# A change to a kernel

A Trainium2 kernel in raw Bass. Each change is traced through the code before it is run; then its result is given, and at the end why.

## The inputs

From the reference program:

~~~python
D_MODEL = 2048
BATCH = 1
SEQ = 256
DEPTH = 1
DEC_BATCH = 8
DEC_SEQ = 1
PAST_LEN = 2048
PAGE_SIZE = 128
A_HEADS = 12
A_HD = 64
A_W = A_HEADS * A_HD
BRANCHES = ((128, 1), (512, 4), (2048, 16))
MAX_WIN = max(w for w, _ in BRANCHES)
A_SCALE = A_HD ** -0.5
NUM_BUCKETS = 32
MAX_DISTANCE = MAX_WIN
POOL_WINDOWS = (2, 4, 8, 16)
POOL_G = len(POOL_WINDOWS)
POOL_W = D_MODEL - A_W
POOL_C = POOL_W // POOL_G
POOL_HIST = max(POOL_WINDOWS) - 1
IN_W = 3 * A_W + POOL_W
N_MEM = 256
X_HEADS = 4
X_HD = 128
X_W = X_HEADS * X_HD
X_SCALE = X_HD ** -0.5
N_GROUPS = 4
E_PER_GROUP = 8
N_EXPERTS = N_GROUPS * E_PER_GROUP
TOP_K = 2
D_EXPERT = 512
MOE_BLOCK = 128
EPS = 1e-6
kernel_name = "hymba_dilated_pool_hmoe_step"
~~~

The reference program's inputs, by name, type and shape:

~~~text
x_prompt: float32 [1, 256, 2048]
x_sample: float32 [8, 1, 2048]
cache_win_k: float32 [1, 8, 2048, 12, 64]
cache_win_v: float32 [1, 8, 2048, 12, 64]
state_pool: float32 [1, 8, 15, 1280]
cache_mem_k: float32 [1, 8, 256, 4, 128]
cache_mem_v: float32 [1, 8, 256, 4, 128]
mem_prompt: float32 [1, 256, 2048]
rel_bias: float32 [32, 12]
norm_mix_g: float32 [1, 2048]
w_in: float32 [1, 2048, 3584]
q_norm_g: float32 [1, 64]
k_norm_g: float32 [1, 64]
pool_w: float32 [1, 4, 320, 320]
pool_scale: float32 [1, 1280]
w_out: float32 [1, 2048, 2048]
norm_cross_g: float32 [1, 2048]
norm_mem_g: float32 [1, 2048]
w_cq: float32 [1, 2048, 512]
w_ck: float32 [1, 2048, 512]
w_cv: float32 [1, 2048, 512]
cq_norm_g: float32 [1, 128]
ck_norm_g: float32 [1, 128]
w_co: float32 [1, 512, 2048]
norm_ffn_g: float32 [1, 2048]
w_rg: float32 [1, 2048, 4]
b_rg: float32 [1, 4]
w_re: float32 [1, 2048, 32]
b_re: float32 [1, 32]
w_e_gate: float32 [1, 32, 2048, 512]
w_e_up: float32 [1, 32, 2048, 512]
w_e_down: float32 [1, 32, 512, 2048]
~~~

## The kernel

This version passes the check below. Parts that the changes do not touch are left out, as marked.

~~~python
from contextlib import ExitStack
import math
import numpy as np
import concourse.bass as bass
from concourse import mybir
F32 = mybir.dt.float32
I32 = mybir.dt.int32
U32 = mybir.dt.uint32
ALU = mybir.AluOpType
ACT = mybir.ActivationFunctionType
AX = mybir.AxisListType
P = 128
D = 2048
KT = D // P
SEQ = 256
PT = SEQ // P
NB = 8
TOK = SEQ + NB
TC = SEQ + 32
H, HD = 12, 64
AW = H * HD
# ... lines 22 to 27 left out
WB = 2048
NM = 256
XH, XD = 4, 128
XW = XH * XD
# ... lines 32 to 47 left out
def bias_columns(dist):
    dist = np.asarray(dist)
    out = np.zeros((NBUCKET + 1, len(dist)), np.float32)
    for c, d in enumerate(dist):
# ... lines 52 to 70 left out
def constants():
# ... lines 72 to 85 left out
    full = np.zeros((PG, SEQ, SEQ), np.float32)
    for g, w in enumerate(POOL_WINDOWS):
        for t in range(SEQ):
# ... lines 89 to 95 left out
    for g, w in enumerate(POOL_WINDOWS):
# ... lines 97 to 99 left out
    for i in range(4):
        for h in range(H):
            part("mask")[32 * i + h, h * HD:(h + 1) * HD] = 1.0
        for h in range(XH):
# ... lines 104 to 108 left out
def hybrid_decoder_layer(nc, a):
    with ExitStack() as ctx:
        def sem(name):
            return ctx.enter_context(nc.semaphore(name))
        def sb(name, shape, dt=F32):
            return ctx.enter_context(nc.sbuf_tensor(name, shape, dt))
        bias_dram = nc.dram_tensor("bias_rows", (H, 384), F32, kind="Internal").ap()
        xn_dram = nc.dram_tensor("moe_in", (4 * TOK, D // 4), F32, kind="Internal").ap()
        TABLE = 2 * P * -(-(NBLK + 1) * BLK // (2 * P))
        table = nc.dram_tensor("moe_table", (TABLE, 4), U32, kind="Internal").ap()
        ys_dram = nc.dram_tensor("moe_out", (NBLK * BLK, D), F32, kind="Internal").ap()
        ring = sb("ring", [P, 3, 8192])
# ... lines 121 to 128 stand in the diff
        s_in = sb("s_in", [P, 3, 2, P])
        psm = sb("psm", [P, 2, NDEC])
        moec = sb("moec", [P, 2 * NE + 3 + OVB + 12])
        quarters = sb("quarters", [P, 3, 4], U32)
        row_i = sb("row_i", [P, 1], U32)
        zero_i = sb("zero_i", [P, TABLE // P * 4], U32)
        poolsc = sb("poolsc", [P, 2, PG, NB])
        sel = sb("sel", [P, 4])
        gT = sb("gT", [P, 4, KT])
        gqk = sb("gqk", [P, 2, HD])
        gxx = sb("gxx", [P, 2, XD])
        psc = sb("psc", [P, PW // P])
        st = sb("st", [P, 152])
        slot_i = sb("slot_i", [P, 2, 3], U32)
        gates = sb("gates", [P, 2, 3])
        ov_i = sb("ov_i", [1, OVB + 1], I32)
        slot2 = ring[:, 2, :]
        mixT = slot2[:, 0:KT * TC].rearrange("p (k t) -> p k t", k=KT)
        hmT = slot2[:, 0:KT * NM].rearrange("p (k t) -> p k t", k=KT)
        AFTER_MIX = KT * TC
# ... lines 149 to 155 stand in the diff
        hankel = qkt_flat
        ohp = qkt_flat[:, 0:384]
        ohs = qkt_flat[:, 384:384 + NDEC]
        brow = qkt_flat[:, 768:768 + 384]
        sq = qkt_flat[:, 1536:1536 + 2 * AW]
        zf = z[:].rearrange("p t n -> p (t n)")
        CK, CV, IN0 = 0, 1, 2
        POOLW = IN0 + NCH
        WOUT = POOLW + 1
        CQ, CO = WOUT + 4, WOUT + 5
        pslot = ring[:, POOLW % 2, :]
# ... lines 167 to 174 left out
        h_flat = hT[:].rearrange("p k t -> p (k t)")
        kbuf, vbuf = ([r[:, lo:lo + 3 * AW].rearrange("p (t n) -> p t n", t=3) for r, lo in rs]
                      for rs in (((slot2, 0), (slot2, 3 * AW)), ((h_flat, 0), (h_flat, 3 * AW), (qkt_flat, 0))))
        norm_dump = h_flat[:, 0:D]
        mask = after_mix[:, 0:AW]
        masked = after_mix[:, AW:2 * AW]
        memr = zf[:, 0:2 * D].rearrange("p (t n) -> p t n", t=2)
        msq = zf[:, 2 * D:2 * D + XW]
        mk = z[:, 2, IN_W - 4 * XW:IN_W - 2 * XW].rearrange("p (t n) -> p t n", t=2)
        mv = z[:, 2, IN_W - 2 * XW:IN_W].rearrange("p (t n) -> p t n", t=2)
        xq = zf[:, 0:3 * XW].rearrange("p (t n) -> p t n", t=3)
        xqT = zf[:, 1536:1536 + XH * SEQ].rearrange("p (h t) -> p h t", h=XH)
        xsq = zf[:, 2560:2560 + XW]
        oT = slot2[:, 0:XH * TC].rearrange("p (h t) -> p h t", h=XH)
        xprb = slot2[:, 1152:2176].rearrange("p (b j) -> p b j", b=2)
# ... lines 190 to 195 stand in the diff
        M0 = 3 * D
        ffn_dump = zf[:, M0 + 900:M0 + 900 + D]
        wr = zf[:, M0:M0 + KT * 36].rearrange("p (k n) -> p k n", k=KT)
        b36 = zf[0:36, M0 + 576:M0 + 577]
        LT = zf[0:36, M0 + 580:M0 + 580 + TOK]
        rt = zf[:, M0 + 900:M0 + 900 + 1600]
        xe = zf[:, M0 + 2560:M0 + 3072]
        XT = zf[:, M0 + 3072:M0 + 3584].rearrange("p (j s) -> p j s", j=4)
# ... lines 204 to 210 stand in the diff
        w_landed = [sem("w_landed0"), sem("w_landed1")]
        v_filled, v_freed = sem("v_filled"), sem("v_freed")
        a_filled, a_freed = sem("a_filled"), sem("a_freed")
# ... lines 214 to 220 stand in the diff
        keys_stored, rows_stored, stored = sem("keys_stored"), sem("rows_stored"), sem("stored")
        copied = sem("copied")
        biased, exped, probs_ready = sem("biased"), sem("exped"), sem("probs_ready")
        poolc_landed, state_landed = sem("poolc_landed"), sem("state_landed")
        key_landed = [sem(f"key_landed{i}") for i in range(2)]
        val_landed = [sem(f"val_landed{i}") for i in range(3)]
        xkv_landed = [sem(f"xkv_landed{i}") for i in range(XKVB)]
        keys_used, vals_used = sem("keys_used"), sem("vals_used")
        s_biased, s_exped, s_probs = sem("s_biased"), sem("s_exped"), sem("s_probs")
        mask_landed = sem("mask_landed")
        mem_landed = [sem("mem_landed0"), sem("mem_landed1")]
        mem_stored, mv_landed = sem("mem_stored"), sem("mv_landed")
        router_landed = sem("router_landed")
        xn_ready, exp_in, exp_out = sem("xn_ready"), sem("exp_in"), sem("exp_out")
        pairs_ready, over_cols_ready = sem("pairs_ready"), sem("over_cols_ready")
        slots_ready, scattered = sem("slots_ready"), sem("scattered")
# ... lines 237 to 242 stand in the diff
        y_ready, y_stored = sem("y_ready"), sem("y_stored")
        y_gathered = [sem(f"y_gathered{i}") for i in range(6)]
        x_final = sem("x_final")
        cdr = a["const"]
        def cc(name, p=P):
            lo, hi = CONST_AT[name]
            return cdr[0:p, lo:hi]
        def wk(i):
            return ring[:, i % 2, :].rearrange("p (k n) -> p k n", k=KT)
# ... lines 252 to 257 left out
        FLIPS = H * SEQ // 512
        A_MEM = 4
        A_QKT = A_MEM + 2 * NCH + 6
        A_ATT = A_QKT + 2 * H
        A_SEL = A_ATT + 2 + 10 + 2 + 1
        A_DEC = A_ATT + 2 + 20 + 2
        A_XQT = A_DEC + 2 + 2
        V_MK = 2 + 8 + 1
        V_PRE = V_MK + 1 + 12
        QUERIES = {4: (0, 1, 2), 5: (3, 4, 5), 6: (6, 7)}
        V_QUERY = {4: 2 * 2, 5: 2 * 5, 6: 2 * 8}
        V_IN = V_PRE + NCH + FLIPS + 2 * NB
        V_WOUT = V_IN + 2 + H + 4 + 12
        V_CQ = V_WOUT + 12 + 1
        V_XP = V_CQ + XH
# ... lines 273 to 278 stand in the diff
            elif i < POOLW:
                n = i - IN0
                eng.wait_ge(v_filled, V_PRE + n + 1 + (FLIPS if n > 1 else 0) + V_QUERY.get(n, 0))
            elif i == POOLW:
                eng.wait_ge(a_filled, A_DEC - 1)
            elif i < CQ:
                eng.wait_ge(v_filled, V_WOUT - 12 + 3 * (i - WOUT + 1))
            else:
                eng.wait_ge(v_filled, {CQ: V_CQ, CO: V_CO}[i])
# ... lines 288 to 297 left out
        def _(sp):
            def big(i):
                if i >= 2:
                    piece_used(sp, i - 2)
                done = w_landed[i % 2]
                if IN0 <= i < POOLW:
                    n = i - IN0
                    src = a["w_in"][0][:, 512 * n:512 * n + 512].rearrange("(p k) n -> p k n", k=KT)
# ... lines 306 to 314 left out
                elif WOUT <= i < CQ:
                    n = i - WOUT
                    src = a["w_out"][0][:, 512 * n:512 * n + 512].rearrange("(k p) n -> p k n", p=P)
                elif i < CO:
                    w = {CK: "w_ck", CV: "w_cv", CQ: "w_cq"}[i]
                    src = a[w][0].rearrange("(p k) n -> p k n", k=KT)
                else:
                    src = a["w_co"][0].rearrange("(k p) n -> p k n", p=P)
                    sp.dma_start(ring[:, i % 2, :].rearrange("p (k n) -> p k n", k=XH), src).then_inc(done, 16)
                    return
                sp.dma_start(wk(i), src).then_inc(done, 16)
            for t in range(2):
                sp.dma_start(memr[:, t], a["mem_prompt"][0, P * t:P * t + P]).then_inc(mem_landed[t], 16)
            for dst, src in ((ident[:], cc("ident")), (rb[0:NBUCKET], a["rel_bias"]),
# ... lines 329 to 331 left out
                sp.dma_start(dst, src).then_inc(const_landed, 16)
            sp.wait_ge(zeros_ready, 1)
            for i in range(4):
                sp.dma_start(rbs[0:NBUCKET, i, 0:H], a["rel_bias"]).then_inc(const_landed, 16)
            for i, g in enumerate(("norm_mix_g", "norm_mem_g", "norm_cross_g", "norm_ffn_g")):
                sp.dma_start(gT[:, i, :], a[g][0].rearrange("(p k) -> p k", k=KT)).then_inc(const_landed, 16)
            for i, g in enumerate(("q_norm_g", "k_norm_g")):
                sp.dma_start(gqk[:, i, :], a[g].to_broadcast([P, HD])).then_inc(const_landed, 16)
            for i, g in enumerate(("cq_norm_g", "ck_norm_g")):
# ... lines 341 to 344 left out
            sp.dma_start(x3[:, 0:2, :], a["x_prompt"][0].rearrange("(t p) n -> p t n", p=P)).then_inc(x_landed, 16)
            sp.wait_ge(zeros_ready, 2)
            sp.dma_start(x3[0:NB, 2, :], a["x_sample"][:, 0]).then_inc(x_landed, 16)
            big(1)
            sp.wait_ge(v_freed, 2)
            sp.dma_start(bias_dram[:, :], brow[0:H, :]).then_inc(brow_stored, 16)
            sp.wait_ge(brow_stored, 16)
            sp.dma_start(hankel.rearrange("p (h j) -> p h j", h=H),
                         bass.AP(tensor=bias_dram.tensor, offset=0, ap=[[1, P], [384, H], [1, SEQ]]))\
# ... lines 354 to 361 left out
            for dst, src in ((a["win_k_prompt"][0, 0].rearrange("(t p) h e -> p t (h e)", p=P), z[:, 0:2, AW:2 * AW]),
                             (a["win_k_sample"][0, :, WB - 1].rearrange("b h e -> b (h e)"), z[0:NB, 2, AW:2 * AW])):
                sp.dma_start(dst, src).then_inc(keys_stored, 16)
            for i in range(IN0 + 6, POOLW + 1):
                big(i)
            piece_used(sp, POOLW - 2)
            sp.dma_start(state[0:NB * HIST, :], a["state_pool"][0].rearrange("b s n -> (b s) n")).then_inc(state_landed, 16)
            sp.wait_ge(a_freed, A_MEM + 2 * NCH)
            sp.wait_ge(v_freed, V_IN)
            for dst, src in ((a["win_v_prompt"][0, 0].rearrange("(t p) h e -> p t (h e)", p=P), z[:, 0:2, 2 * AW:3 * AW]),
# ... lines 372 to 374 left out
                sp.dma_start(dst, src).then_inc(rows_stored, 16)
            sp.wait_ge(keys_stored, 2 * 16)
            sp.wait_ge(a_freed, A_QKT)
            sp.dma_start(poolc, cc("pool")).then_inc(poolc_landed, 16)
            sp.wait_ge(rows_stored, 4 * 16)
            for i in range(WOUT, CO + 1):
                big(i)
                if i == WOUT + 2:
                    sp.wait_ge(mem_stored, 2 * 16)
                    sp.dma_start(mv, a["mem_v_prompt"][0, 0].rearrange("(t p) h e -> p t (h e)", p=P)).then_inc(mv_landed, 16)
                    for w, lo, n in (("w_rg", 0, NG), ("w_re", NG, NE)):
# ... lines 386 to 418 stand in the diff
            n_over = sp.value_load(ov_i[0:1, OVB:OVB + 1], min_val=0, max_val=OVB)
            with sp.If(n_over > 0):
                with sp.Fori(NE, NBLK) as i:
                    expert_weights(i, sp.value_load(ov_i[0:1, bass.ds(i - NE, 1)], min_val=0, max_val=NE - 1))
            for t in range(3):
                sp.wait_ge(x_final, t + 1)
                if t < 2:
                    sp.dma_start(a["y_prompt"][0, t * P:(t + 1) * P, :], x3[:, t, :]).then_inc(stored, 16)
                else:
                    sp.dma_start(a["y_sample"][:, 0], x3[0:NB, 2, :]).then_inc(stored, 16)
# ... lines 429 to 434 left out
        def _(pool):
            pool.wait_ge(zeros_ready, 3)
            pool.dma_start(table.rearrange("(p r) c -> p (r c)", p=P), zero_i[:]).then_inc(table_zeroed, 16)
            def cache_copy(i):
                b, kv = i // 2, i % 2
                src = a[("cache_win_k", "cache_win_v")[kv]][0, b, 1:WB].rearrange("s h e -> (s h e)")
                dst = a[("win_k_sample", "win_v_sample")[kv]][0, b, 0:WB - 1].rearrange("s h e -> (s h e)")
                pool.dma_start(dst.rearrange("(p f) -> p f", p=96), src.rearrange("(p f) -> p f", p=96)).then_inc(copied, 16)
            for i in range(5):
                piece_used(pool, CK + i)
# ... lines 445 to 461 left out
            piece_used(pool, POOLW - 1)
            pool.wait_ge(a_freed, A_MEM + 2 * NCH)
            for b in range(NB):
                if b == 2:
                    for i in range(7, 9):
                        cache_copy(i)
                    pool.wait_ge(biased, H)
                    pool.dma_start(mask, cc("mask")).then_inc(mask_landed, 16)
                    pool.wait_ge(a_freed, A_ATT)
# ... lines 471 to 473 left out
            pool.dma_start(a["pool_sample"][0, :, 0:HIST - 1], a["state_pool"][0, :, 1:HIST]).then_inc(copied, 16)
            pool.wait_ge(a_freed, A_DEC)
            pool.dma_start(xmask, cc("xmask")).then_inc(mask_landed, 16)
            for i in range(9, 11):
                cache_copy(i)
            piece_used(pool, WOUT)
            for j in range(2 * NB):
# ... lines 481 to 487 stand in the diff
                        pool.wait_ge(keys_used, NB + j - XKVB + 1)
                    else:
                        pool.wait_ge(vals_used, j - XKVB + 1)
# ... lines 491 to 499 stand in the diff
                for t in range(3):
                    n = P if t < 2 else NB
# ... lines 502 to 508 stand in the diff
                        pool.dma_start(row_i[32 * c:32 * c + 32, :], table[block, c:c + 1]).then_inc(row_i_landed, 16)
            def block_rows(i):
                if not isinstance(i, int):
                    pool.wait_ge(xt_filled, i)
                pool.wait_ge(row_i_landed, 64 * (i + 1))
                pool.nop().then_inc(block_known, 1)
                pool.indirect_dma_start(xe, None, xn_dram[:, :], bass.IndirectOffsetOnAxis(ap=row_i[:, 0:1], axis=0))\
                    .then_inc(xe_landed, 16)
                pool.wait_ge(xe_landed, 16 * (i + 1))
                load_rows_of(slice(BLK, 2 * BLK) if isinstance(i, int) else bass.ds((i + 1) * BLK, BLK))
            def gather_results(blocks):
                pool.wait_ge(y_stored, 64 * blocks)
                pool.wait_ge(dn_used, blocks)
                for t in range(3):
                    for s in range(2):
                        n = P if t < 2 else NB
                        j = 2 * t + s
                        pool.indirect_dma_start(ring[0:n, j // 4, (j % 4) * D:(j % 4 + 1) * D], None,
                                                ys_dram[0:BLK * blocks, :],
                                                bass.IndirectOffsetOnAxis(ap=slot_i[0:n, s, t:t + 1], axis=0))\
# ... lines 529 to 541 left out
        def _(pe):
            nv = na = nd = 0
            mm = nc.tensor.matmul
# ... lines 545 to 550 left out
            def abank():
                nonlocal na
                if na >= 4:
                    pe.wait_ge(a_freed, na - 3)
                na += 1
                return AB[(na - 1) % 4]
            def all_emptied():
                pe.wait_ge(v_freed, nv)
                pe.wait_ge(a_freed, na)
            def norm_turn(rows, first, end):
# ... lines 561 to 563 left out
                for t in range(first, end):
                    cols = rows[:, t, :].rearrange("p (m k) -> p k m", k=KT)
                    for j in range(4):
                        bk = vbank()
                        for k in range(4):
                            last = mm(bk[:, P * k:P * k + P], cols[:, 4 * j + k, :], dg[:, t, :], start=True, stop=True)
                        last.then_inc(v_filled, 1)
            def project(xT, w, nk, tile, bk, filled):
                for k in range(nk):
                    last = mm(bk[:, :], xT[:, k, tile * P:tile * P + P], w[:, k, :], start=(k == 0), stop=(k == nk - 1))
                last.then_inc(filled, 1)
            def project_sample(xT, w, nk, bk, filled):
                for k in range(nk):
                    for c in range(4):
                        last = mm(bk[32 * c:32 * c + 32, 0:P], xT[:, k, SEQ:TC], w[:, k, P * c:P * c + P],
# ... lines 579 to 583 left out
            mm(bk[0:H, 0:384], rb[0:33], ohp[0:33, :], start=True, stop=True).then_inc(v_filled, 1)
            bk = vbank()
            mm(bk[:, 0:NDEC], rbs[0:33].rearrange("p i h -> p (i h)"), ohs[0:33, :], start=True, stop=True)\
# ... lines 587 to 589 left out
            for i in (CK, CV):
                piece_landed(pe, i)
                project(hmT, wk(i), KT, 0, abank(), a_filled)
                project(hmT, wk(i), KT, 1, vbank(), v_filled)
            norm_turn(x3, 0, 3)
# ... lines 595 to 603 left out
            def query_row(rows, lo, n, b):
                bk = vbank()
                mm(bk[:, 0:n], ident[:, b:b + 1].to_broadcast([P, P]), rows[:, 2, lo:lo + n], start=True, stop=True)\
                    .then_inc(v_filled, 1)
            for n in range(NCH):
# ... lines 609 to 618 left out
                project(hT, wk(i), KT, 0, abank(), a_filled)
                next_query()
                project_sample(hT, wk(i), KT, abank(), a_filled)
                next_query()
                project(hT, wk(i), KT, 1, vbank(), v_filled)
                next_query()
                if n == 1:
                    pe.wait_ge(bias_landed, 16)
                    for f in range(FLIPS):
                        mm(vbank()[:, :], flip, hankel[:, 512 * f:512 * f + 512], start=True, stop=True)\
                            .then_inc(v_filled, 1)
            def turn_scores(tiles, offs, base):
                pe.wait_ge(keys_used, NB * (base + 1))
                for hf in range(2):
                    bk = vbank()
                    for t, n in enumerate(tiles):
                        last = nc.tensor.transpose(bk[:, offs[t]:offs[t] + n], s_in[0:n, t, hf, :], ident[0:n, 0:n])
                    last.then_inc(v_filled, 1)
            def turn_probs(tiles, offs, base):
                for hf in range(2):
                    pe.wait_ge(s_probs, 2 * base + hf + 1)
                    bk = abank()
                    for t, n in enumerate(tiles):
# ... lines 642 to 645 left out
            for s in range(2):
                for pair in range(0, H // 2, 2):
# ... lines 648 to 668 left out
            def score_win(h):
                r = slice(64 * (h % 2), 64 * (h % 2) + 64)
                bk = vbank()
                mm(bk[:, 0:P], qkT[r, 0, h // 2, 0:P], qkT[r, 1, h // 2, 0:P], start=True, stop=True)
                mm(bk[:, P:3 * P], qkT[r, 0, h // 2, P:SEQ], qkT[r, 1, h // 2, :], start=True, stop=True)\
# ... lines 674 to 680 left out
            def value_win(h):
                pe.wait_ge(a_freed, turned[h])
# ... lines 683 to 685 left out
                mm(bk[r, 0:SEQ], z[:, 0, v], prT[:, h % 2, 0:SEQ], start=True, stop=False)
                mm(bk[r, P:SEQ], z[:, 1, v], prT[:, h % 2, SEQ:3 * P], start=False, stop=True).then_inc(a_filled, 1)
            attend(H, score_win, turn_win, value_win)
            def pool_channels(c):
                bk = abank()
                parts = [(c // 2, (c % 2) * P, P, 0)] if c < 8 else [(2 * (c - 8) + o, 2 * P, 64, 64 * o) for o in range(2)]
                for g, lo, n, r in parts:
# ... lines 693 to 695 left out
                    mm(bk[o, 0:SEQ], z[:, 0, u], poolA[:, g, :], start=True, stop=False)
                    mm(bk[o, P:SEQ], z[:, 1, u], poolB[:, g, :], start=False, stop=True)
                    mm(bk[o, SEQ:TOK], state[0:NB * HIST, us], poolsc[0:NB * HIST, 0, g, :], start=True, stop=False)
                    last = mm(bk[o, SEQ:TOK], z[0:NB, 2, u], poolsc[0:NB, 1, g, :], start=False, stop=True)
                last.then_inc(a_filled, 1)
            def pool_map(kt):
                bk = abank()
                lo = kt * P
                while lo < kt * P + P:
# ... lines 705 to 708 left out
                    for c in range(3):
# ... lines 710 to 714 left out
                        last = mm(bk[o, 0:TOK], w, x, start=(c == 0), stop=(c == 2))
                    lo += n
                last.then_inc(a_filled, 1)
            def values_of(b, tiles, widths, buf, banks):
                i, hf = b % 4, b // 4
                for bk, (lo, n) in zip(banks, widths):
                    for t, k in enumerate(tiles):
                        last = mm(bk[32 * i:32 * i + 32, 0:n], s_in[0:k, t, hf, 32 * i:32 * i + 32],
# ... lines 723 to 727 left out
            def own_heads(masked_rows, ktiles):
                pe.wait_ge(v_freed, nv)
                bk = abank()
                for k in range(ktiles):
                    last = mm(bk[:, 4 * k:4 * k + 4], masked_rows[:, P * k:P * k + P], sel[:], start=True, stop=True)
# ... lines 733 to 741 left out
            pe.wait_ge(a_freed, A_ATT + 2)
            for b in range(NB):
# ... lines 744 to 750 left out
                if b == 3:
                    pe.wait_ge(a_freed, na)
# ... lines 753 to 755 left out
                if b == 3:
                    own_heads(masked, H // 2)
            own_heads(masked, H // 2)
            all_emptied()
            for i in range(WOUT, WOUT + 4):
                piece_landed(pe, i)
                project(mixT, wk(i), KT, 0, vbank(), v_filled)
                project(mixT, wk(i), KT, 1, vbank(), v_filled)
                project_sample(mixT, wk(i), KT, vbank(), v_filled)
            norm_turn(x3, 0, 3)
            all_emptied()
            piece_landed(pe, CQ)
            project(hT, wk(CQ), KT, 0, abank(), a_filled)
            project_sample(hT, wk(CQ), KT, abank(), a_filled)
            project(hT, wk(CQ), KT, 1, vbank(), v_filled)
# ... lines 771 to 779 left out
            def score_mem(h):
                bk = vbank()
                for t in range(2):
                    last = mm(bk[:, NM * t:NM * t + NM], xqT[:, h, P * t:P * t + P], mkT[:, h, :], start=True, stop=True)
                last.then_inc(v_filled, 1)
            def turn_mem(h):
                bk = abank()
                for m in range(2):
                    for t in range(2):
                        last = nc.tensor.transpose(bk[:, SEQ * m + P * t:SEQ * m + P * t + P],
                                                   xprb[:, h % 2, NM * t + P * m:NM * t + P * m + P], ident[:])
                last.then_inc(a_filled, 1)
                turned[h] = na
            def value_mem(h):
                if h == 0:
                    pe.wait_ge(mv_landed, 16)
                pe.wait_ge(a_freed, turned[h])
                bk = abank()
                for m in range(2):
                    last = mm(bk[:, 0:SEQ], mv[:, m, XD * h:XD * h + XD], xprT[:, h % 2, SEQ * m:SEQ * m + SEQ],
                              start=(m == 0), stop=(m == 1))
                last.then_inc(a_filled, 1)
            attend(XH, score_mem, turn_mem, value_mem)
            pe.wait_ge(a_freed, na)
            piece_landed(pe, CO)
            wo = ring[:, CO % 2, :].rearrange("p (k n) -> p k n", k=XH)
            for n in range(4):
                for t in range(2):
                    project(oT, wo[:, :, 512 * n:512 * n + 512], XH, t, vbank(), v_filled)
                    query_row(xq, 0, XW, 2 * n + t)
            turn_scores((P, P), (0, P), 1)
            norm_turn(x3, 0, 2)
            turn_probs((P, P), (0, P), 1)
            pe.wait_ge(a_freed, na)
            for b in range(NB):
# ... lines 815 to 818 left out
                if b % 4 == 3:
                    own_heads(xmasked, XH)
            all_emptied()
            for n in range(4):
                project_sample(oT, wo[:, :, 512 * n:512 * n + 512], XH, vbank(), v_filled)
            norm_turn(x3, 2, 3)
# ... lines 825 to 827 left out
            for k in range(KT):
                last = mm(bk[0:36, 0:TOK], wr[:, k, :], hT[:, k, 0:TOK], start=(k == 0), stop=(k == KT - 1))
# ... lines 830 to 839 left out
            mm(bk[:, 0:128], ones, before, start=True, stop=False)
            mm(bk[:, 0:96], tri[:], pairs, start=False, stop=True).then_inc(v_filled, 1)
            pe.wait_ge(over_cols_ready, 1)
            bk = vbank()
            mm(bk[:, 0:NE], ones[0:NE, :], rt[0:NE, 224:256], start=True, stop=True).then_inc(v_filled, 1)
            all_emptied()
            def expert(i):
                first = isinstance(i, int) and i == 0
                pe.wait_ge(xe_landed, 16 * (i + 1))
                if not first:
                    pe.wait_ge(xt_ready, i)
                for j in range(4):
                    last = nc.tensor.transpose(pb[0][:, P * j:P * j + P], xe[:, P * j:P * j + P], ident[:])
                last.then_inc(xt_filled, 1)
                pe.wait_ge(xt_ready, i + 1)
                if not first:
                    pe.wait_ge(hid_ready, i)
# ... lines 857 to 867 stand in the diff
                    pe.wait_ge(hidT_ready, i)
                nc.tensor.transpose(pb[2][:, 0:P], hid, ident[:]).then_inc(hidT_filled, 1)
                pe.wait_ge(hidT_ready, i + 1)
                if not first:
                    pe.wait_ge(y_ready, i)
                w = [slot2[:, D * f:D * f + D] for f in range(4)]
                if first:
                    pe.wait_ge(dn_landed, 16)
                elif isinstance(i, int):
                    pe.wait_ge(dn1_landed, 2 * 16)
                    w = [down1[f // 2][:, f % 2] for f in range(4)]
                else:
                    pe.wait_ge(dn_landed, 16 * i)
                for f in range(4):
                    for c in range(4):
                        last = mm(pb[3][32 * c:32 * c + 32, :], aT[:, 32 * f:32 * f + 32], w[f][:, 512 * c:512 * c + 512],
                                  start=(f == 0), stop=(f == 3))
                last.then_inc(dn_used, 1)
# ... lines 886 to 894 left out
        def _(act):
            na = nroot = nsq = 0
# ... lines 897 to 901 left out
            def freed(ins):
                ins.then_inc(a_freed, 1)
            def norm_squares(rows, tiles, dump, col, landed=()):
                nonlocal nroot, nsq
                for t in range(tiles):
                    if t:
                        act.wait_ge(squared, nsq)
                    if landed:
                        act.wait_ge(landed[t], 16)
                    nsq += 1
                    nc.scalar.activation(dump, rows[:, t, :], ACT.Square, accum_out=st[:, col + t:col + t + 1])\
                        .then_inc(squared, 1)
                roots(st[:, col + 3:col + 3 + tiles], st[:, col + 6:col + 6 + tiles])
            def roots(src, dst):
# ... lines 916 to 918 left out
                nc.scalar.activation(dst, src, ACT.Sqrt).then_inc(root_ready, 1)
            def head_squares(rows, t, n, width, dump, heads):
                nonlocal nsq
                nsq += 1
                nc.scalar.activation(dump[0:n, 0:width], rows[0:n, t, 0:width], ACT.Square).then_inc(squared, 1)
# ... lines 924 to 930 left out
            act.wait_ge(squared, nsq)
            norm_squares(x3, 3, norm_dump, 0)
            freed(nc.scalar.copy(mk[:, 0, :], filled()[:, :]))
            act.wait_ge(a_freed, na)
            act.wait_ge(v_freed, V_MK)
            for t in range(2):
                if t:
                    act.wait_ge(mk_normed, t)
                head_squares(mk, t, P, XW, msq, XH)
            freed(nc.scalar.copy(mv[:, 0, :], filled()[:, :]))
            for pair in range(2):
                freed(nc.scalar.copy(mkT[:, 2 * pair:2 * pair + 2, :].rearrange("p j t -> p (j t)"), filled()[:, :]))
            for n in range(NCH):
                if n == 3:
                    act.wait_ge(a_freed, na)
                    act.wait_ge(v_freed, V_PRE + 3 + FLIPS)
                    for t in range(3):
                        if t:
                            act.wait_ge(qk_normed, t)
                        head_squares(z, t, P if t < 2 else NB, 2 * AW, sq, 2 * H)
# ... lines 951 to 954 left out
            for s in range(2):
                for pair in range(0, H // 2, 2):
                    freed(nc.scalar.copy(qkT[:, s, pair:pair + 2, :].rearrange("p j t -> p (j t)"), filled()[:, :]))
# ... lines 958 to 964 left out
            def attend(nh, parts, probs, turn, value):
                nonlocal heads_done
                for s in range(nh + 2):
                    if s < nh:
# ... lines 969 to 971 left out
                        for j, (lo, hi) in enumerate(parts):
# ... lines 973 to 980 left out
            def value_win(h):
                r = slice(64 * (h % 2), 64 * (h % 2) + 64)
                freed(nc.scalar.copy(mixT[r, h // 2, 0:SEQ], filled()[r, 0:SEQ]))
            attend(H, ((0, P), (P, 3 * P)), prb, lambda h: freed(nc.scalar.copy(prT[:, h % 2, :], filled()[:, 0:384])),
# ... lines 985 to 989 left out
            def probs_back(tiles):
                for hf in range(2):
                    bk = filled()
                    for t, n in enumerate(tiles):
                        last = nc.scalar.copy(s_in[0:n, t, hf, :], bk[0:n, P * t:P * t + P])
                    freed(last)
            def sample_out(dst, kts, hf):
                bk = filled()
                freed(nc.scalar.copy(dst[:, 0:kts, SEQ + 4 * hf:SEQ + 4 * hf + 4],
                                     bk[:, 0:4 * kts].rearrange("p (k b) -> p k b", b=4)))
            probs_back(DEC_ROWS)
            for c in range(10):
                pool_channels(c)
            for kt in range(10):
                pool_map(kt)
                if kt == 1:
                    sample_out(mixT, H // 2, 0)
# ... lines 1007 to 1016 stand in the diff
                chunk_squares(n, range(3))
            roots(st[:, 3:6], st[:, 6:9])
            freed(nc.scalar.copy(xq[:, 0, :], filled()[:, :]))
            sample_rows(xq, filled(), 0)
            act.wait_ge(a_freed, na)
            for done, t in enumerate((0, 2, 1)):
                if done:
# ... lines 1024 to 1026 left out
                head_squares(xq, t, P if t < 2 else NB, XW, xsq, XH)
# ... lines 1028 to 1030 left out
            attend(XH, ((0, NM), (NM, 2 * NM)), xprb, lambda h: freed(nc.scalar.copy(xprT[:, h % 2, :], filled()[:, :])),
                   lambda h: freed(nc.scalar.copy(oT[:, h, 0:SEQ], filled()[:, 0:SEQ])))
            for n in range(4):
                act.wait_ge(v_freed, V_XP + 4 * n + 3)
                chunk_squares(n, range(2))
            sample_exps(1, NM)
            roots(st[:, 3:5], st[:, 6:8])
            probs_back((P, P))
            for hf in range(2):
                sample_out(oT, XH, hf)
            for n in range(4):
# ... lines 1042 to 1047 stand in the diff
            nc.scalar.activation(rt[:, 1312:1315], rt[:, 1312:1315], ACT.Exp).then_inc(exp_out, 1)
            def expert(i):
                first = isinstance(i, int)
                act.wait_ge(gu_used[1], i + 1)
                nc.scalar.activation(ge, pb[1][:, 0:P], ACT.Exp, scale=-1.0).then_inc(gate_exp, 1)
                act.wait_ge(hidT_filled, i + 1)
                nc.scalar.copy(aT, pb[2][:, 0:P]).then_inc(hidT_ready, 1)
                act.wait_ge(dn_used, i + 1)
                if not first:
                    act.wait_ge(y_stored, 64 * i)
                nc.scalar.copy(yo, pb[3][:, :]).then_inc(y_ready, 1)
                act.wait_ge(y_ready, i + 1)
                rows = ys_dram[0:BLK] if first else ys_dram[bass.ds(i * BLK, BLK)]
# ... lines 1061 to 1070 left out
        def _(dve):
            nv = nseq = nroot = nsq = 0
# ... lines 1073 to 1089 left out
            def norm_scales(first, end, col=0, chunks=1):
                nonlocal nsq
                nsq += (end - first) * chunks
                dve.wait_ge(squared, nsq)
                if chunks > 1:
                    link(V.tensor_reduce(st[:, first:end], st[:, 12 + 4 * first:12 + 4 * end].rearrange("p (t n) -> p t n", n=4),
                                         AX.X, ALU.add))
                mean_root(*(st[:, col + c + first:col + c + end] for c in (0, 3, 6, 9)), D)
                for t in range(first, end):
                    last = V.tensor_scalar(dg[:, t, :], ident[:], st[:, col + 9 + t:col + 10 + t], None, ALU.mult)
                last.then_inc(diag_ready, 1)
            def norm_rows(first, end, gain, dst):
                for t in range(first, end):
                    for j in range(4):
                        n = P if t < 2 else 32
                        src = filled()[:, :].rearrange("p (k m) -> p k m", k=4)[:, :, 0:n]
                        V.tensor_tensor(dst[:, 4 * j:4 * j + 4, P * t:P * t + n], src,
                                        gT[:, gain, 4 * j:4 * j + 4].unsqueeze(2).to_broadcast([P, 4, n]), ALU.mult)\
                            .then_inc(v_freed, 1)
            def head_norm(rows, t, n, heads, width, squares, gain, done):
                nonlocal nsq
                nsq += 1
                dve.wait_ge(squared, nsq)
# ... lines 1113 to 1117 left out
                gs = [gain[0:n, g, :].unsqueeze(1) for g in (range(2) if heads == 2 * H else done[1])]
                per = heads // len(gs)
                for i, g in enumerate(gs):
# ... lines 1121 to 1123 left out
            def sample_scores(buf, b, tiles, widths, heads_of, width):
                hf, i = b // 4, b % 4
                rows = buf[b % len(buf)]
                for (lo, n) in widths:
                    src = rows[:, :, lo:lo + n]
                    V.tensor_tensor(src, src, filled()[:, 0:n].unsqueeze(1).to_broadcast([P, tiles, n]), ALU.mult)\
# ... lines 1130 to 1151 left out
            V.memset(x3[:, 2, :], 0.0).then_inc(zeros_ready, 1)
# ... lines 1153 to 1159 left out
            V.tensor_copy(brow[0:H, :], filled()[0:H, 0:384]).then_inc(v_freed, 1)
# ... lines 1161 to 1166 left out
            assert nv == V_MK
            dve.wait_ge(v_freed, nv)
            for t in range(2):
                head_norm(mk, t, P, XH, XD, msq, gxx, (mk_normed, (1,)))
            V.tensor_copy(mv[:, 1, :], filled()[:, :]).then_inc(v_freed, 1)
            dve.wait_ge(v_freed, nv)
            dve.wait_ge(a_freed, 2)
            dve.nop().then_inc(mk_normed, 1)
            norm_rows(0, 3, 0, hT)
            assert nv == V_PRE
            piece_used(dve, CV)
            V.memset(kbuf[0][96:P, 1:3], 0.0)
            V.memset(kbuf[1][96:P, 1:3], 0.0).then_inc(pads_ready, 1)
            for i in range(NCH):
                queries = iter(QUERIES.get(i, ()))
                def next_scores():
                    for b in queries:
                        key_ready(dve, b)
                        sample_scores(kbuf, b, 3, ((0, 512), (512, 256)), H, HD)
# ... lines 1186 to 1192 left out
                if i == 2:
                    dve.wait_ge(v_freed, nv)
                    dve.wait_ge(a_freed, A_MEM + 2 * 3)
                    for t in range(3):
                        head_norm(z, t, P if t < 2 else NB, 2 * H, HD, sq, gqk, (qk_normed, None))
            assert nv == V_IN
# ... lines 1199 to 1203 left out
            def attend(nh, parts, probs, enter, a_before):
                nonlocal heads_done
                for s in range(nh + 1):
                    if s < nh:
                        bk = filled()
                        if s >= 2:
                            dve.wait_ge(a_freed, a_before + turn_job(s - 2) + 1)
# ... lines 1211 to 1213 left out
                        for j, (lo, hi) in enumerate(parts):
# ... lines 1215 to 1217 left out
                    if s >= 1:
# ... lines 1219 to 1225 left out
                        for j, (lo, hi) in enumerate(parts):
# ... lines 1227 to 1229 left out
            def enter_win(h, bk):
                V.scalar_tensor_tensor(out=prb[:, h % 2, 0:P], in0=bk[:, 0:P], scalar=HD ** -0.5, in1=bias[:, h, P:SEQ],
# ... lines 1232 to 1235 left out
            dve.wait_ge(a_freed, A_QKT)
            attend(H, ((0, P), (P, 3 * P)), prb, enter_win, A_QKT)
            def sample_mask(widths, out, m, a_before):
                for hf in range(2):
                    if hf:
                        dve.wait_ge(a_freed, a_before + 1)
# ... lines 1242 to 1246 left out
            def add_prompt(n, t):
                c = slice(512 * n, 512 * n + 512)
                V.tensor_tensor(x3[:, t, c], filled()[:, :], x3[:, t, c], ALU.add).then_inc(v_freed, 1)
# ... lines 1250 to 1387 left out
            def expert(i):
                first = isinstance(i, int)
                dve.wait_ge(xt_filled, i + 1)
                if not first:
                    dve.wait_ge(gu_used[1], i)
# ... lines 1393 to 1400 left out
                V.tensor_tensor(gd, pb[1][:, 0:P], gr, ALU.mult).then_inc(hid_seq, 1)
                dve.wait_ge(hid_seq, 3 * i + 3)
                V.tensor_tensor(hid, pb[1][:, P:2 * P], gd, ALU.mult).then_inc(hid_ready, 1)
# ... lines 1404 to 1444 left out
~~~

## The check

Each version is built for the chip and then run in the instruction-level simulator with its race detector on. The run must end, and the outputs must be finite and agree with the reference within bounds. A version can fail by a data race, a semaphore race, a deadlock, NaN or inf, wrong values, a read of memory that it has not written, or a refusal by the build. The simulator fills memory that was never written with NaN and refuses most reads of bytes that still belong to an earlier tile.

## Change 1, to the kernel above

~~~diff
--- before.py
+++ after.py
@@ -121,8 +121,9 @@
         x3 = sb("x3", [P, 3, D])
         hT = sb("hT", [P, KT, TC])
         z = sb("z", [P, 3, IN_W])
-        mkT = sb("mkT", [P, XH, NM])
-        qkT = sb("qkT", [P, 2, H // 2, SEQ])
+        qkm = sb("qkm", [P, 4096])
+        mkT = qkm[:, H * SEQ:].rearrange("p (h m) -> p h m", h=XH)
+        qkT = qkm[:, 0:H * SEQ].rearrange("p (a h t) -> p a h t", a=2, h=H // 2)
         ident = sb("ident", [P, P])
         tri = sb("tri", [P, P])
         dg = sb("dg", [P, 3, P])
@@ -149,7 +150,7 @@
         bias = slot2[:, AFTER_MIX:AFTER_MIX + H * SEQ].rearrange("p (h j) -> p h j", h=H)
         bias_flat = after_mix = slot2[:, AFTER_MIX:AFTER_MIX + H * SEQ]
         biasS = slot2[:, AFTER_MIX + H * SEQ:AFTER_MIX + H * SEQ + NDEC]
-        qkt_flat = qkT[:].rearrange("p a h t -> p (a h t)")
+        qkt_flat = qkm[:, 0:H * SEQ]
         rb = psm[:, 0, 0:H]
         rbs = psm[:, 0, 16:144].rearrange("p (i h) -> p i h", i=4)
         flip = slot2[:, 8192 - P:8192]
@@ -190,6 +191,7 @@
         xprT = slot2[:, 2176:3200].rearrange("p (b j) -> p b j", b=2)
         xkv = [zf[:, lo:lo + 2 * XW].rearrange("p (t n) -> p t n", t=2) for lo in (3072, 4096, 5120, 7168, 8192)]
         XKVB = len(xkv)
+        chunk_dump = after_mix[:, 1536:2048]
         xmask = after_mix[:, 2048:2560]
         xmasked = after_mix[:, 2560:3072]
         xn = zf[:, 0:3 * D].rearrange("p (t n) -> p t n", t=3)
@@ -204,7 +206,8 @@
         ge, gd, gr, hid, aT = (zf[:, M0 + 3584 + 128 * i:M0 + 3712 + 128 * i] for i in range(5))
         yo = rt[:, 0:512]
         ones = ge
-        down1 = [r.rearrange("p (k n) -> p k n", k=2) for r in (h_flat[:, 0:4096], zf[:, 0:4096])]
+        down1 = [r.rearrange("p (k n) -> p k n", k=2) for r in (qkm[:, :], h_flat[:, 0:4096])]
+        gu1 = zf[:, 0:4096].rearrange("p (m k n) -> p m k n", m=2, k=4)
         pb = [ctx.enter_context(nc.psum_tensor(f"pb{i}", [P, 512], F32)) for i in range(8)]
         VB, AB = pb[0:4], pb[4:8]
         const_landed, x_landed = sem("const_landed"), sem("x_landed")
@@ -214,7 +217,7 @@
         dve_seq = sem("dve_seq")
         squared, mean_ready, root_ready, diag_ready = sem("squared"), sem("mean_ready"), sem("root_ready"), sem("diag_ready")
         zeros_ready, pads_ready = sem("zeros_ready"), sem("pads_ready")
-        table_zeroed, xn_stored, row_i_landed = sem("table_zeroed"), sem("xn_stored"), sem("row_i_landed")
+        table_zeroed, xn_stored, row_i_landed = sem("table_zeroed"), [sem("xn_stored0"), sem("xn_stored1")], sem("row_i_landed")
         block_known = sem("block_known")
         brow_stored, bias_landed = sem("brow_stored"), sem("bias_landed")
         qk_normed, mk_normed, xq_normed = sem("qk_normed"), sem("mk_normed"), sem("xq_normed")
@@ -237,6 +240,7 @@
         xe_landed = sem("xe_landed")
         gu_landed, gu_used = [sem("gu_landed0"), sem("gu_landed1")], [sem("gu_used0"), sem("gu_used1")]
         dn_landed, dn1_landed, dn_used = sem("dn_landed"), sem("dn1_landed"), sem("dn_used")
+        gu1_landed = sem("gu1_landed")
         xt_filled, xt_ready = sem("xt_filled"), sem("xt_ready")
         gate_exp, hid_seq, hid_ready = sem("gate_exp"), sem("hid_seq"), sem("hid_ready")
         hidT_filled, hidT_ready = sem("hidT_filled"), sem("hidT_ready")
@@ -273,6 +277,7 @@
         V_XR = V_XP + 8 + NB + 2 + 8
         V_CO = V_XR + 2 + 4
         N_CONST = 22
+        N_SQUARED = 2 + 3 + 2 + 3 + 3 + 12 + 12
         def piece_used(eng, i):
             if i < IN0:
                 eng.wait_ge(v_filled, V_MK + i)
@@ -386,33 +391,41 @@
                         sp.dma_start(wr[:, :, lo:lo + n], a[w][0].rearrange("(p k) n -> p k n", k=KT)).then_inc(router_landed, 16)
                     for w, lo, n in (("b_rg", 0, NG), ("b_re", NG, NE)):
                         sp.dma_start(b36[lo:lo + n, :], a[w][0].rearrange("(n o) -> n o", o=1)).then_inc(router_landed, 16)
-            def expert_weights(i, e):
-                first = isinstance(i, int) and i == 0
-                if isinstance(i, int) and i == 1:
-                    w = a["w_e_down"][0][e].rearrange("(k p) n -> p k n", p=P)
-                    sp.wait_ge(v_freed, V_CO + 4 + 1)
-                    sp.dma_start(down1[0], w[:, 0:2]).then_inc(dn1_landed, 16)
-                    sp.wait_ge(xn_stored, 2 * 16)
-                    sp.dma_start(down1[1], w[:, 2:4]).then_inc(dn1_landed, 16)
-                for half in range(2):
-                    if first:
-                        piece_used(sp, CQ + half)
-                    else:
-                        sp.wait_ge(gu_used[half], i)
-                    for m, w in enumerate(("w_e_gate", "w_e_up")):
-                        src = a[w][0][e] if isinstance(i, int) else a[w][0][bass.ds(e, 1)].rearrange("o k n -> (o k) n")
-                        sp.dma_start(ring[:, half, 4096 * m:4096 * m + 4096].rearrange("p (k n) -> p k n", k=8),
-                                     src.rearrange("(p k) n -> p k n", k=KT)[:, 8 * half:8 * half + 8, :])\
-                            .then_inc(gu_landed[half], 16)
-                if isinstance(i, int) and i == 1:
-                    return
-                if not first:
-                    sp.wait_ge(dn_used, i)
-                src = a["w_e_down"][0][e] if first else a["w_e_down"][0][bass.ds(e, 1)].rearrange("o k n -> (o k) n")
+            def gate_up(i, e, half, k0=0):
+                for m in range(2):
+                    w = a[("w_e_gate", "w_e_up")[m]][0]
+                    src = w[e] if isinstance(i, int) else w[bass.ds(e, 1)].rearrange("o k n -> (o k) n")
+                    sp.dma_start(ring[:, half, 4096 * m:4096 * m + 4096].rearrange("p (k n) -> p k n", k=8)[:, k0:],
+                                 src.rearrange("(p k) n -> p k n", k=KT)[:, 8 * half + k0:8 * half + 8, :])\
+                        .then_inc(gu_landed[half], 16)
+            def down(i, e):
+                src = a["w_e_down"][0][e] if isinstance(i, int) else a["w_e_down"][0][bass.ds(e, 1)].rearrange("o k n -> (o k) n")
                 sp.dma_start(slot2.rearrange("p (k n) -> p k n", k=4), src.rearrange("(k p) n -> p k n", p=P))\
                     .then_inc(dn_landed, 16)
-            expert_weights(0, 0)
-            expert_weights(1, 1)
+            def expert_weights(i, e):
+                for half in range(2):
+                    sp.wait_ge(gu_used[half], i)
+                    gate_up(i, e, half)
+                sp.wait_ge(dn_used, i)
+                down(i, e)
+            w1 = a["w_e_down"][0][1].rearrange("(k p) n -> p k n", p=P)
+            piece_used(sp, CQ)
+            gate_up(0, 0, 0)
+            sp.wait_ge(a_freed, A_XQT + 2 * XH)
+            sp.dma_start(down1[0], w1[:, 0:2]).then_inc(dn1_landed, 16)
+            piece_used(sp, CO)
+            gate_up(0, 0, 1)
+            sp.wait_ge(squared, N_SQUARED)
+            down(0, 0)
+            sp.wait_ge(xn_stored[0], 16)
+            for m, w in enumerate(("w_e_gate", "w_e_up")):
+                sp.dma_start(gu1[:, m], a[w][0][1].rearrange("(p k) n -> p k n", k=KT)[:, 0:4, :]).then_inc(gu1_landed, 16)
+            sp.wait_ge(v_freed, V_CO + 4 + 1)
+            sp.dma_start(down1[1], w1[:, 2:4]).then_inc(dn1_landed, 16)
+            sp.wait_ge(gu_used[0], 1)
+            gate_up(1, 1, 0, 4)
+            sp.wait_ge(gu_used[1], 1)
+            gate_up(1, 1, 1)
             with sp.Fori(2, NE) as i:
                 expert_weights(i, i)
             sp.wait_ge(slots_ready, 1)
@@ -481,7 +494,7 @@
                 kv, b = j // NB, j % NB
                 if j == XKVB:
                     for i in range(11, 16):
-                        piece_used(pool, WOUT + min(i - 11, 3))
+                        piece_used(pool, WOUT + (1, 2, 3, 3, 4)[i - 11])
                         cache_copy(i)
                 if j >= XKVB:
                     if j - XKVB < NB:
@@ -491,9 +504,9 @@
                 c = a[("cache_mem_k", "cache_mem_v")[kv]][0, b].rearrange("(t p) h e -> p t (h e)", p=P)
                 pool.dma_start(xkv[j % XKVB], c).then_inc(xkv_landed[j % XKVB], 16)
             pool.wait_ge(xn_ready, 2)
-            pool.dma_start(xn_dram[0:4 * SEQ].rearrange("(t p c) n -> p t (c n)", t=2, c=4), xn[:, 0:2, :]).then_inc(xn_stored, 16)
+            pool.dma_start(xn_dram[0:4 * SEQ].rearrange("(t p c) n -> p t (c n)", t=2, c=4), xn[:, 0:2, :]).then_inc(xn_stored[0], 16)
             pool.wait_ge(xn_ready, 3)
-            pool.dma_start(xn_dram[4 * SEQ:].rearrange("(p c) n -> p (c n)", c=4), xn[0:NB, 2, :]).then_inc(xn_stored, 16)
+            pool.dma_start(xn_dram[4 * SEQ:].rearrange("(p c) n -> p (c n)", c=4), xn[0:NB, 2, :]).then_inc(xn_stored[1], 16)
             pool.wait_ge(table_zeroed, 16)
             pool.wait_ge(slots_ready, 1)
             for s in range(2):
@@ -502,7 +515,8 @@
                     pool.indirect_dma_start(table[:, :], bass.IndirectOffsetOnAxis(ap=slot_i[0:n, s, t:t + 1], axis=0),
                                             quarters[0:n, t, :], None).then_inc(scattered, 16)
             pool.wait_ge(scattered, 6 * 16)
-            pool.wait_ge(xn_stored, 2 * 16)
+            for s in xn_stored:
+                pool.wait_ge(s, 16)
             def load_rows_of(block):
                 with nc.allow_non_contiguous_dma(reason="128 numbers, one per partition"):
                     for c in range(4):
@@ -857,11 +871,15 @@
                 for half in range(2):
                     pe.wait_ge(gu_landed[half], 32 * (i + 1))
                     w = ring[:, half, :].rearrange("p (m k n) -> p m k n", m=2, k=8)
+                    block1 = isinstance(i, int) and i == 1 and half == 0
+                    if block1:
+                        pe.wait_ge(gu1_landed, 2 * 16)
                     for k8 in range(8):
                         k = 8 * half + k8
                         for c in range(4):
+                            wk8 = (gu1 if block1 and k8 < 4 else w)[:, :, k8, P * c:P * c + P]
                             last = mm(pb[1][32 * c:32 * c + 32, 0:256], XT[:, k % 4, 32 * (k // 4):32 * (k // 4) + 32],
-                                      w[:, :, k8, P * c:P * c + P], start=(k == 0), stop=(k == KT - 1))
+                                      wk8, start=(k == 0), stop=(k == KT - 1))
                     last.then_inc(gu_used[half], 1)
                 pe.wait_ge(hid_ready, i + 1)
                 if not first:
@@ -1007,10 +1025,10 @@
             sample_out(mixT, H // 2, 1)
             def chunk_squares(n, tiles):
                 nonlocal nsq
-                act.wait_ge(squared, nsq)
                 for t in tiles:
+                    act.wait_ge(squared, nsq)
                     nsq += 1
-                    nc.scalar.activation(qkt_flat[:, 512 * t:512 * t + 512], x3[:, t, 512 * n:512 * n + 512], ACT.Square,
+                    nc.scalar.activation(chunk_dump, x3[:, t, 512 * n:512 * n + 512], ACT.Square,
                                          accum_out=st[:, 12 + 4 * t + n:13 + 4 * t + n]).then_inc(squared, 1)
             for n in range(4):
                 act.wait_ge(v_freed, V_WOUT - 12 + 3 * (n + 1))
@@ -1042,6 +1060,7 @@
                 act.wait_ge(v_freed, V_XR + 2 + n + 1)
                 chunk_squares(n, range(2, 3))
             roots(st[:, 5:6], st[:, 8:9])
+            assert nsq == N_SQUARED
             act.wait_ge(exp_in, 1)
             nc.scalar.activation(rt[:, 1300:1312], rt[:, 1300:1312], ACT.Exp).then_inc(exp_out, 1)
             act.wait_ge(exp_in, 2)
~~~

### Trace

1. Hunks, in order.
   - `mkT` and `qkT` become views of one tensor `qkm` [P, 4096].
   - `qkt_flat` becomes a view of `qkm`.
   - New `chunk_dump = after_mix[:, 1536:2048]`.
   - `down1` moves to `qkm` and `h_flat`; new `gu1` is `zf[:, 0:4096]`.
   - `xn_stored` becomes two semaphores; `gu1_landed` and `N_SQUARED` are added.
   - The SP weight schedule is rewritten.
   - A pool cache copy now waits for `WOUT + 4`.
   - The xn stores and their wait use the split semaphores.
   - PE block 1, half 0 reads `gu1` for k8 < 4.
   - `chunk_squares` gets a new dump and a wait per tile.
   - An assert on `nsq` is added.

2. `qkm`. H*SEQ = 3072, and XH*NM = 1024, total 4096 floats, 16 KiB per partition. The two old tensors took 12 + 4 KiB, so space does not grow. The views split as a=2, h=6, t=256 and h=4, m=256. Slices such as `qkT[:, s, pair:pair + 2, :]` stay contiguous, so their `rearrange` to `p (j t)` is still formable.

3. `chunk_dump`. AFTER_MIX = 16*288 = 4608, so the dump is slot2 columns 6144 to 6656. `mixT` ends at 4608, `masked` at 4608+1536 = 6144, `xmask` starts at 6656 and `xmasked` at 7168; `oT`, `xprb` and `xprT` end at 3200. All are disjoint. `bias` did cover these columns, but its readers in `enter_win` come before the pool waits `biased` for H, and ACT reaches the first `chunk_squares` only after `v_freed` V_WOUT-9, far past the window attention. The definitions in lines 167 to 174 are not printed; bias occupied the whole range during window attention, which excludes any buffer live then.

4. Do the tiles now sharing one dump race as writes? `act.wait_ge(squared, nsq)` sits inside the tile loop, before `nsq += 1`, so each Square waits for the previous one. The `accum_out` columns 12+4t+n remain distinct. The dump is ordered.

5. N_SQUARED = 2+3+2+3+3+12+12 = 37. Printed calls: x3 norm 3, mk heads 2, z heads 3, xq heads 3, WOUT chunks 4*3 = 12, cross chunks 4*2 + 4*1 = 12. That is 35, and the memory norm, in lines left out, supplies 2 for the two tiles of `mem_landed`. The sum agrees with the assert.

6. `down(0, 0)` overwrites all of slot2. Are its readers and writers finished? SP has passed `piece_used(sp, CO)`, which waits `v_filled` V_CO, after the last `project_sample(oT, ...)`. `own_heads(xmasked, ...)` precedes that on PE. The dump writes end at `squared` 37, which SP also waits for. Both kinds of use are covered.

7. `down1[0]` writes qkm after `a_freed` ≥ A_XQT + 8. A_XQT = A_DEC+2+2 counts two xq copies and two xqT copies, with `attend(XH, ...)` adding four turns and four values. The last value follows turn 3, which follows the probabilities of `score_mem(3)`, the last reader of `mkT`. Late use of `qkt_flat` was the old chunk dump, now moved away; `sq` serves only the z heads, and the third `vbuf` the window decode, before A_DEC. No printed line touches qkm later except block 1's `down1[0]` matmuls.

8. `down1[1]` is `h_flat[:, 0:4096]`, written after `v_freed` ≥ V_CO + 4 + 1. That covers four banks of the sample turn and the router bank; the router matmuls over `hT[:, k, 0:TOK]` finished before that bank could be emptied. PE picks `down1[f // 2][:, f % 2]`: f = 0, 1 from qkm, holding w[:, 0:2], and f = 2, 3 from h_flat, holding w[:, 2:4]. Contents match.

9. `gu1` is zf 0 to 4096, exactly `xn[:, 0:2, :]` with D = 2048. The SP load waits `xn_stored[0]` 16. Only the store of those two tiles raises it, and a DMA's full 16 means its data has landed, as the Trainium skill's DMA page says. Could the tile-2 store supply part of the count? It raises `xn_stored[1]`, so it cannot. Older tenants `xq`, `xqT`, `xsq` and `xkv[0]` were already overwritten by xn before this store. `wr` begins at 6144 and `rt` at 7044, both outside.

10. Indices for block 1. `gu1[:, m]` receives k 0:4, shape [P, 4, 512]. `gate_up(1, 1, 0, 4)` fills ring half 0 with k 4:8; its source slice is 8*0+4 to 8, and the destination `[:, k0:]` has four planes. PE takes `gu1` for k8 0 to 3 and ring for 4 to 7, each rhs [P, 2, 128], 256 columns. Half 1 has `block1` false and k0 = 0. Each operand has the right values and form.

11. Semaphore values. `gu_landed[0]`: 32 after block 0, 64 after block 1; PE waits 32*(i+1) at i = 0 and 1. Block 1's increments are issued only after `gu_used[0]` 1, hence after PE passed its wait at 32. Half 1 is the same with `gu_used[1]`. `gu1_landed` reaches 32 for two DMAs, as waited. `dn1_landed` reaches 32, waited in full. `dn_landed`: 16 from block 0, none from block 1, 32 from i = 2; PE waits 16*i = 32 there. At i = 2 SP waits `gu_used` ≥ 2 and `dn_used` ≥ 2; at the last loop trip i = 31 PE needs 496, which is 1 + 30 downs of 16. These agree.

12. Is there a cycle? SP waits for V_CQ, mem attention, V_CO, squared 37, xn store, router drain, then `gu_used[0]` 1. Each earlier stage needs only CO, mv and router loads, which SP issued before. Block 0 on PE needs ring halves and `dn_landed` 16, all issued before SP waits `gu_used`. The pool's path to `xe_landed` needs xn stores and slots, not block 1 weights. No cycle appears.

13. The pool wait: i = 15 calls `piece_used(pool, CQ)`, i.e. `v_filled` V_CQ, before key load j = 5. V_CQ is reached by WOUT projections, a norm turn and the CQ projection, none of which reads `xkv`; query rows come in the CO loop. Loads 0 to 4 are already issued. It clears, and the number of copies stays five.

14. The pool's gather of rows waits both `xn_stored` semaphores at 16 each, equal in effect to the old 32. `block1` is False for loop variables through `isinstance`, so no register comparison is built. The new DMAs go to SBUF from SP without a cast.

15. Weighing: no fault was found. The riskiest accesses are the shared `chunk_dump` inside slot2, closed by `sp.wait_ge(squared, N_SQUARED)`, and the early load into qkm, closed by the wait at A_XQT + 2*XH. What remains is an unseen buffer in the omitted lines. The forecast is that the version passes.

Verdict before the run: it passes the check (chance of passing: 87 in 100).

### Result

The version passed the check.

## Why change 1 passed

A near version failed with a semaphore race:

~~~text
SemaphoreRace: Pool (I-393) increments semaphore 116:xn_stored from 16 to 32 and is not ordered after SP (I-152)'s wait for it >= 16, which can be met by Pool (I-391) (incremented it to 16) and also by this update: on hardware the wait may pass after either.
~~~

From that version to this one (the hunks that bear on the fault; 4 others are left out):

~~~diff
--- before.py
+++ after.py
@@ -218,5 +218,5 @@
         squared, mean_ready, root_ready, diag_ready = sem("squared"), sem("mean_ready"), sem("root_ready"), sem("diag_ready")
         zeros_ready, pads_ready = sem("zeros_ready"), sem("pads_ready")
-        table_zeroed, xn_stored, row_i_landed = sem("table_zeroed"), sem("xn_stored"), sem("row_i_landed")
+        table_zeroed, xn_stored, row_i_landed = sem("table_zeroed"), [sem("xn_stored0"), sem("xn_stored1")], sem("row_i_landed")
         block_known = sem("block_known")
         brow_stored, bias_landed = sem("brow_stored"), sem("bias_landed")
@@ -417,11 +418,11 @@
             sp.wait_ge(squared, N_SQUARED)
             down(0, 0)
-            sp.wait_ge(xn_stored, 16)
-            sp.wait_ge(gu_landed[0], 32)
-            sp.dma_start(gate1, a["w_e_gate"][0][1].rearrange("(p k) n -> p k n", k=KT)[:, 0:8, :]).then_inc(gu_landed[0], 16)
+            sp.wait_ge(xn_stored[0], 16)
+            for m, w in enumerate(("w_e_gate", "w_e_up")):
+                sp.dma_start(gu1[:, m], a[w][0][1].rearrange("(p k) n -> p k n", k=KT)[:, 0:4, :]).then_inc(gu1_landed, 16)
             sp.wait_ge(v_freed, V_CO + 4 + 1)
             sp.dma_start(down1[1], w1[:, 2:4]).then_inc(dn1_landed, 16)
             sp.wait_ge(gu_used[0], 1)
-            gate_up(1, 1, 0, (1,))
+            gate_up(1, 1, 0, 4)
             sp.wait_ge(gu_used[1], 1)
             gate_up(1, 1, 1)
@@ -504,7 +505,7 @@
                 pool.dma_start(xkv[j % XKVB], c).then_inc(xkv_landed[j % XKVB], 16)
             pool.wait_ge(xn_ready, 2)
-            pool.dma_start(xn_dram[0:4 * SEQ].rearrange("(t p c) n -> p t (c n)", t=2, c=4), xn[:, 0:2, :]).then_inc(xn_stored, 16)
+            pool.dma_start(xn_dram[0:4 * SEQ].rearrange("(t p c) n -> p t (c n)", t=2, c=4), xn[:, 0:2, :]).then_inc(xn_stored[0], 16)
             pool.wait_ge(xn_ready, 3)
-            pool.dma_start(xn_dram[4 * SEQ:].rearrange("(p c) n -> p (c n)", c=4), xn[0:NB, 2, :]).then_inc(xn_stored, 16)
+            pool.dma_start(xn_dram[4 * SEQ:].rearrange("(p c) n -> p (c n)", c=4), xn[0:NB, 2, :]).then_inc(xn_stored[1], 16)
             pool.wait_ge(table_zeroed, 16)
             pool.wait_ge(slots_ready, 1)
@@ -515,5 +516,6 @@
                                             quarters[0:n, t, :], None).then_inc(scattered, 16)
             pool.wait_ge(scattered, 6 * 16)
-            pool.wait_ge(xn_stored, 2 * 16)
+            for s in xn_stored:
+                pool.wait_ge(s, 16)
             def load_rows_of(block):
                 with nc.allow_non_contiguous_dma(reason="128 numbers, one per partition"):
~~~

The easiest place to break is the new early load into `gu1`, `zf[:, 0:4096]`. Those are the bytes of `xn[:, 0:2, :]`, which the pool's first store may still be reading. SP must wait for that store alone, while a second store of `xn[0:NB, 2, :]` may also be in flight.

The near version made both stores increment one `xn_stored` and had SP do `sp.wait_ge(xn_stored, 16)`. Its message says Pool (I-393) raises the semaphore from 16 to 32 with no order after SP (I-152)'s wait, which Pool (I-391) or this update can meet. I-391 is likely the two-tile store and I-393 the tile-2 store.

The rule comes from the message. The Trainium skill's DMA page gives the mechanism: two DMAs in flight on one semaphore can fill a partial count before the first has landed. On a chip, the load could overwrite rows not yet stored (not run).

Here `.then_inc(xn_stored[0], 16)` has a single producer, and `sp.wait_ge(xn_stored[0], 16)` asks for its full count. The second store uses `xn_stored[1]`, and the pool waits for both. The kernel before the change kept one semaphore but was protected by `sp.wait_ge(xn_stored, 2 * 16)`, the total of both stores.

The trace in hindsight. The forecast was right. Step 9 decided it: it asked whether the tile-2 store could supply part of the count and closed that with `xn_stored[1]`.

Step 12 has a false clause: "Each earlier stage needs only CO, mv and router loads". Those stages also need the `WOUT` and `CQ` pieces from SP, and the stage before V_CO needs the pool's 2 * NB = 16 `xkv` loads. None of these depends on a later SP instruction, so its finding of no cycle stands.

Step 3 (unprinted buffer definitions), step 5 (the memory norm's 2 squares) and step 7 (the two xqT copies) rested on left-out lines. The pass settles the count of 37 through the assert, and in the simulator the overlap doubts about `chunk_dump` and `qkm`.

To carry over. When a change lets an engine wait for the first of two DMAs that count on one semaphore, check that the second cannot supply that count: the first needs its own semaphore, or the wait needs the total of both, or the second's increment must be ordered after the wait or after the first's increment.
